# A change to a kernel

A Trainium2 kernel in Tile. Each change is traced through the code before it is run; then its result is given, and at the end why.

## The inputs

From the reference program:

~~~python
D_MODEL = 1024
BATCH = 1
SEQ = 1024
DEPTH = 1
DEC_BATCH = 1
DEC_SEQ = 32
PAST_LEN = 512
CHUNK = 64
MIX_WIDTH = D_MODEL
GLA_WIDTH = MIX_WIDTH // 2
GLA_HEADS = 4
GLA_DV = GLA_WIDTH // GLA_HEADS
GLA_DK = GLA_DV // 2
GLA_KEY_WIDTH = GLA_HEADS * GLA_DK
GLA_RANK = 16
GLA_GATE_TEMP = 16.0
GMLP_WIDTH = MIX_WIDTH - GLA_WIDTH
GMLP_GROUPS = 4
GMLP_GROUP_DIM = GMLP_WIDTH // GMLP_GROUPS
GMLP_CHUNK = 128
D_FF = 4 * D_MODEL
N_IN = 2 * GLA_KEY_WIDTH + 2 * GLA_WIDTH + GLA_RANK + 2 * GMLP_WIDTH
DN_ALPHA = (2 * DEPTH) ** 0.25
DN_BETA = (8 * DEPTH) ** -0.25
LN_EPS = 1e-5
RMS_EPS = 1e-6
kernel_name = "hybrid_gla_gmlp_streaming_encoder_step"
_first_inputs = setup_inputs
_narrow_inputs = setup_inputs
~~~

The reference program's inputs, by name, type and shape:

~~~text
x_prompt: float32 [1, 1024, 1024]
x_sample: float32 [1, 32, 1024]
state_gla: float32 [1, 1, 4, 64, 128]
c_prompt: float32 [1, 1024]
c_sample: float32 [1, 1024]
ln_in_g: float32 [1024]
ln_in_b: float32 [1024]
w_ada: float32 [1, 1024, 6144]
b_ada: float32 [1, 6144]
w_in: float32 [1, 1024, 2576]
w_gate2: float32 [1, 16, 256]
b_gate2: float32 [1, 256]
gla_norm_g: float32 [1, 128]
gmlp_ln_g: float32 [1, 512]
gmlp_ln_b: float32 [1, 512]
w_spatial: float32 [1, 4, 128, 128]
b_spatial: float32 [1, 4, 128]
w_o: float32 [1, 1024, 1024]
b_o: float32 [1, 1024]
ln1_g: float32 [1, 1024]
ln1_b: float32 [1, 1024]
w_up: float32 [1, 1024, 4096]
b_up: float32 [1, 4096]
w_down: float32 [1, 4096, 1024]
b_down: float32 [1, 1024]
ln2_g: float32 [1, 1024]
ln2_b: float32 [1, 1024]
~~~

## The kernel

This version passes the check below. Parts that the changes do not touch are left out, as marked.

~~~python
import math
from contextlib import ExitStack
import numpy as np
import concourse.bacc as _bacc
import concourse.bass as bass
import concourse.tile as tile
from concourse import mybir
from concourse.bass_utils import run_bass_kernel_spmd as _run
F32 = mybir.dt.float32
F32R = mybir.dt.float32r
U32 = mybir.dt.uint32
AF = mybir.ActivationFunctionType
ALU = mybir.AluOpType
AX = mybir.AxisListType
PSUM = bass.MemoryType.PSUM
DRAM = bass.MemoryType.DRAM
P = 128
D = 1024
T = 1056
KT = 8
ALPHA = 2.0 ** 0.25
LN_EPS = 1e-5
RMS_EPS = 1e-6
GCLAMP = -640.0
RSH = 2.0 ** -16
BLK = [(0, 384), (384, 384), (768, 288)]
WIN = [[(0, 128, 0), (128, 128, 0), (256, 128, 0)],
       [(0, 128, 0), (128, 128, 0), (256, 128, 0)],
       [(0, 128, 0), (128, 128, 0), (256, 32, 1)]]
# ... lines 30 to 37 left out
U_Q, U_K, U_R, U_ZU, U_V, U_ZV, U_O, U_UP, U_DN, U_ADA = 0, 2, 4, 8, 12, 16, 20, 28, 60, 92
# ... lines 39 to 41 left out
        self.now = 0.0
        self.streams = []
    def add(self, gen, prio):
        s = [prio, self.now, gen, None]
        self.streams.append(s)
        self.streams.sort(key=lambda x: x[0])
        return s
# ... lines 49 to 74 left out
def cost(n):
    return max(n / 2.4, 106.0) + 2.0
def build(tc, io):
    nc = tc.nc
    V, S, G, PE, DM = nc.vector, nc.scalar, nc.gpsimd, nc.tensor, nc.sync
    order = Order()
    ctx = ExitStack()
    with ctx:
# ... lines 83 to 89 stand in the diff
        bufs_of = {"t1": 2, "tmp": 2}
        def mm():
            return cur["ps"].tile([P, 512], F32, tag="mm", name="mm", bufs=cur["mm"])
        pv = cst.tile([P, NPV], F32, name="pv")
        DM.dma_start(pv, io["pv"])
# ... lines 95 to 100 left out
        def col(name, k, n=1):
            o = PV[name][0]
            return pv[:, o + k:o + k + n]
        def colb(ap, w):
            return ap.rearrange("p (k o) -> p k o", o=1).to_broadcast([P, w, 2])
        def bc2(name, k=0, w=None):
# ... lines 107 to 114 stand in the diff
            def ahead(self, nl, ns):
                while len(self.raw) < min(nl, len(self.us)) or len(self.hl) < min(ns, len(self.us)):
                    if len(self.raw) - len(self.hl) < 2 and len(self.raw) < min(nl, len(self.us)):
                        st = wp.tile([P, 1024], F32, tag="wst", name="wst", bufs=2)
                        DM.dma_start(st, io["w"][self.us[len(self.raw)]])
                        self.raw.append(st)
                    else:
                        hl = wp.tile([P, 2, 1024], F32R, tag="whl", name="whl", bufs=3)
                        split(hl, self.raw[len(self.hl)])
                        self.hl.append(hl)
            def get(self, u, n=1):
                assert self.us[self.i] == u, (self.us[self.i], u)
                r0 = self.i
                self.i += n
                self.ahead(r0 + 5, r0 + 3)
                return self.hl[r0:self.i] if n > 1 else self.hl[r0]
# ... lines 131 to 135 left out
        def ada_half(pt, h, units):
            for k in range(KT):
                g = k % 4
                PE.matmul(pt[32 * g:32 * g + 32, 256 * h:256 * h + 256], sc[:, k],
                          units[k // 4][:, 256 * (k % 4):256 * (k % 4) + 256],
                          start=(k < 4), stop=(k >= 4), tile_position=(0, 32 * g))
        def ada_ev(pt, pool, bufs):
            ev = pool.tile([P, 512], F32, tag="ge", name="adaev", bufs=bufs)
            V.tensor_copy(ev, pt)
            return ev
        def ada_fin(ev, t0s):
            tp = mm()
            for t in range(4):
                PE.transpose(tp[:, 128 * t:128 * t + 128], ev[:, 128 * t:128 * t + 128], ident)
            tv = tp.rearrange("p (t g c) -> p t c g", t=4, g=4)
            for h, t0 in enumerate(t0s):
                dst = mod[:, t0:t0 + 2, :]
                V.tensor_reduce(dst, tv[:, 2 * h:2 * h + 2, 0:2, :], AX.X, ALU.add)
                V.tensor_tensor(dst, dst, bc2("b_ada", t0, 2), ALU.add)
        def modc(c, k=0, w=8):
# ... lines 156 to 168 stand in the diff
            V.tensor_scalar(nb[:n], mv[:n, 0:1], rs[:n], -1.0, ALU.mult, ALU.mult)
            return rs, nb
        def turn(tiles, b, k):
            pt = mm()
            for (off, n, _), t in zip(WIN[b], tiles):
# ... lines 174 to 184 left out
        PASS = ((0, 0), (0, 1), (1, 0))
        def fm_mm(pt, hl, act, n, korder, done):
            ks = list(korder)
            for i, k in enumerate(ks):
                for j, (a, b_) in enumerate(PASS):
                    PE.matmul(pt[:, :n], hl[:, a, 128 * k:128 * k + 128], act[:, b_, k, :n],
                              start=(i == 0 and j == 0), stop=(i == 7 and j == 2))
                if i % 2 == 1:
                    if i == 7:
                        done(pt)
# ... lines 195 to 216 stand in the diff
                            S.activation(ge[:, :n], pt[:, :n], func)
# ... lines 218 to 226 stand in the diff
        for g in range(7):
            main_units += [U_DN + 4 * g, U_UP + 4 * g + 4, U_DN + 4 * g + 1, U_UP + 4 * g + 5,
                           U_DN + 4 * g + 2, U_DN + 4 * g + 3, U_UP + 4 * g + 6, U_UP + 4 * g + 7]
        main_units += [U_DN + 28 + dp for dp in range(4)] * 3
# ... lines 231 to 237 stand in the diff
                sent[0] = max(sent[0], order.now) + nbytes / 290.0
                at[key] = sent[0] + 3000.0
            def load_x(b, wi, t):
                off, n, _ = WIN[b][wi]
                s0 = BLK[b][0] + off
                DM.dma_start(t[:n], io["x"][s0:s0 + n])
# ... lines 244 to 253 stand in the diff
            f2 = actp.tile([P, 2, 1024], F32, tag="fm2", name="st2")
            stage = [f0[:, i] for i in range(3)] + [f1[:, i] for i in range(3)] + [f2[:, i] for i in range(2)]
            for _ in range(3):
                t = wp.tile([P, 2, 1024], F32, tag="whl", name="wst2", bufs=3)
                stage += [t[:, 0], t[:, 1]]
            ua, zraw, zvw = [], [], []
            def load_ada(kp):
                r = []
                for i, (cb, j) in enumerate(((4 + kp, 0), (4 + kp, 1), (kp, 0), (kp, 1))):
                    if not stage:
                        f = actp.tile([P, 2, 1024], F32, tag="fm0", name="st3")
                        stage.extend([f[:, 0], f[:, 1]])
                    t = stage.pop(0)
                    DM.dma_start(t, io["w"][U_ADA + 2 * cb + j])
                    r.append(t)
                ua.append(r)
                loaded(("ada", kp), 4 * 524288)
            def load_zv(i):
                st = wp.tile([P, 1024], F32, tag="wst", name="wst", bufs=2)
                DM.dma_start(st, io["w"][U_ZV + i])
                zraw.append(st)
# ... lines 275 to 321 stand in the diff
                zvw.append(hl)
# ... lines 323 to 344 stand in the diff
                for g in range(4):
                    PE.matmul(pt[:, 128 * g:128 * g + 128], ones, wsT[:, g], start=True, stop=True)
                for g in range(4):
                    V.scalar_tensor_tensor(spb[:, g], pt[:, 128 * g:128 * g + 128], col("gmlp_ln_b", g), spb[:, g],
                                           ALU.mult, ALU.add)
            def zv_rows(pt, b, off, n, c):
# ... lines 351 to 365 stand in the diff
                              start=True, stop=True)
# ... lines 367 to 436 stand in the diff
            wgl = pb.tile([P, KT, 16], F32, name="wgl")
            wg2 = pb.tile([96, 256], F32, name="wg2")
            wgr = pb.tile([P, KT, 32], F32R, name="wgr")
            msk = pb.tile([P, 4, 32], U32, name="msk")
# ... lines 441 to 456 left out
            def act(*a, **k):
                with tc.issue_after(exp_set[0]):
                    S.activation(*a, **k)
# ... lines 460 to 470 left out
                return pb.tile([P, 384], F32, tag="tmp", name=name, bufs=2)
# ... lines 472 to 510 left out
            def gate(pr):
                p = pr.p
                for b in range(3):
                    n = BLK[b][1]
                    yield lambda: prs[0].elem + prs[1].elem >= 3 * (3 * p + b - 1)
                    pt = mm()
                    r = slice(32 * b, 32 * b + 32)
                    PE.matmul(pt[:, :n], wg2[r, 128 * p:128 * p + 128], glr[r, :n], start=True, stop=True,
                              tile_position=(32 * b, 0))
                    e = tmp384("e")
                    bg = col("b_gate2", p)
                    S.activation(e[:, :n], pt[:, :n], AF.Abs, bias=bg)
                    act(e[:, :n], e[:, :n], AF.Exp, scale=-1.0)
                    act(e[:, :n], e[:, :n], AF.Ln, bias=cb_[:, 0:1])
                    g = tmp384("g")
                    V.tensor_scalar(g[:, :n], pt[:, :n], bg, 0.0, ALU.add, ALU.min)
                    V.tensor_tensor(g[:, :n], g[:, :n], e[:, :n], ALU.subtract)
# ... lines 528 to 542 stand in the diff
            R16 = 1.0 / 16.0
            LV = (64, 32, 16, 8, 4)
# ... lines 545 to 551 stand in the diff
                el = pb.tile([P, 1], F32, tag="el", name="el", bufs=2)
                last = bb[:, w - 1:w]
                G.tensor_tensor(x[:, 2, :w], last.to_broadcast([P, w]), bb, ALU.subtract)
                zs = [z[:, i, :w].rearrange("p (n h s) -> p n h s", h=2, s=LV[i]) for i in range(5) if i >= l0]
                hv = lambda t, s: t.rearrange("p (n h s) -> p n h s", h=2, s=s)
                for i in range(l0, 5):
                    s = LV[i]
                    zz, bv, nn = zs[i - l0], hv(bb, s), w // (2 * s)
# ... lines 560 to 566 stand in the diff
                act(z[:, l0:5, :w], z[:, l0:5, :w], AF.Exp, scale=R16)
                V.tensor_tensor(x[:, 0, :w], x[:, 0, :w], q, ALU.mult)
                V.tensor_tensor(x[:, 1, :w], x[:, 1, :w], k, ALU.mult)
                for i in range(l0, 5):
                    s = LV[i]
                    zz = zs[i - l0]
                    V.tensor_tensor(zz[:, :, 1], zz[:, :, 1], hv(q, s)[:, :, 1], ALU.mult)
                    V.tensor_tensor(zz[:, :, 0], zz[:, :, 0], hv(k, s)[:, :, 0], ALU.mult)
                G.tensor_tensor(x[:, 2, :w], x[:, 2, :w], k, ALU.mult)
# ... lines 576 to 582 stand in the diff
                gw = wcount[0]
                wcount[0] += 1
                att, cmp = att_t[gw % 2], cmp_t[gw % 2]
                gt = psb.tile([P, 2, 512], F32, tag="g", name="gt", bufs=1)
                for hd in range(2):
                    r = slice(64 * hd, 64 * hd + 64)
                    for li in range(4):
                        kz, qz = (z[:, li + 2], z[:, li + 2]) if li < 3 else (x[:, 1], x[:, 0])
                        for g in range(w // 32):
                            cs = slice(32 * g, 32 * g + 32)
# ... lines 593 to 603 left out
                ks = pb.tile([P, 128], F32, tag="ks", name="ks", bufs=2)
# ... lines 605 to 616 left out
            def outp(pr, b, wi, zx, ak, o):
# ... lines 618 to 621 left out
                st = pr.st[c]
                first = (c == 0 and b == 0 and wi == 0)
                ds = mm()
# ... lines 625 to 627 left out
                for hd in range(2):
                    ov = o[hd][:, off:off + w]
                    r = slice(64 * hd, 64 * hd + 64)
                    if not first:
# ... lines 632 to 640 stand in the diff
            def gla_norm(pr, b, obs):
                n = BLK[b][1]
                sqs = []
# ... lines 644 to 665 left out
            def gla(pr):
                nxt = None
                for b in range(3):
                    o = [psb.tile([P, 512], F32, tag="o", name="o", bufs=2) for _ in range(2)]
                    for wi in range(3):
# ... lines 671 to 675 left out
                        w = WIN[b][wi][1]
                        ak = gram(pr, b, wi, zx)
                        j = 3 * b + wi + 1
                        yield (2700 if w == 128 else 1700), 200
# ... lines 680 to 686 stand in the diff
                            obs = []
                            for hd in range(2):
                                ob = pb.tile([P, 384], F32, tag="ob", name="ob", bufs=2)
                                S.copy(ob[:, :n], o[hd][:, :n])
# ... lines 691 to 695 left out
            def ada_stream():
                for i in range(8):
                    cb = (8, 10, 16, 18, 12, 14, 20, 22)[i]
                    pt = mm()
                    for h in range(2):
# ... lines 701 to 707 left out
                        if h == 1:
                            ev = ada_ev(pt, pb, 1)
# ... lines 710 to 713 left out
                    yield 450, 0
            G1, G2, gb1, a2, c2, c3 = (vec(n) for n in ("G1", "G2", "gb1", "a2", "c2", "c3"))
            ag1 = cst.tile([P, KT], F32, name="ag1")
# ... lines 717 to 722 stand in the diff
                V.tensor_scalar(G2, modc(5), 1.0, None, ALU.add)
                V.tensor_tensor(c3, G2, bc2("b_down"), ALU.mult)
                V.scalar_tensor_tensor(c3, bc2("ln1_b"), ALPHA, c3, ALU.mult, ALU.add)
                V.tensor_scalar(ag1, col("ln1_g", 0, 8), ALPHA, None, ALU.mult)
            mhl, y = [None] * 3, [None] * 3
            KO = (4, 5, 6, 7, 0, 1, 2, 3)
            def mix_split(b):
# ... lines 730 to 752 stand in the diff
                consts_b()
                yield from proj_act(U_R, range(4), AF.Silu, pb, "tmp")
                exp_set.append(tc.keep_in_program_order(S.preload_act_table_set("natural_log_exp_and_others")).ins)
                yield from proj_glr()
                order.add(gate(prs[0]), 1)
                yield from proj_qk(prs[0], "k")
# ... lines 759 to 774 stand in the diff
            order.run(m)
        with tc.tile_pool(name="pd", bufs=1, reuse_waits="tile") as pd, \
                tc.tile_pool(name="psd", bufs=1, space=PSUM, reuse_waits="tile") as psd:
            cur["ps"], cur["mm"] = psd, 8
            bufs_of["tmp"] = 3
            h2, acc = [None] * 3, [None] * 3
            def to_rows(src, off, n):
                pts = []
                for hf in range(2):
                    pt = mm()
# ... lines 785 to 799 stand in the diff
                accb = actp.tile([P, KT, BLK[b][1]], F32, tag=f"fm{b}", name=f"acc{b}")
                for k in range(KT):
                    pt = turn(tl, b, k)
# ... lines 803 to 810 stand in the diff
            def up_tile(hl, m, f, b):
                s0, n = BLK[b]
                def done(pt):
                    t = pd.tile([P, 384], F32, tag="tmp", name="rl", bufs=3)
# ... lines 815 to 820 left out
            def new_f():
                return pd.tile([P, 2, T], F32R, tag="f", name="f", bufs=6)
# ... lines 823 to 828 left out
            def down(g, dp, fs, bs):
                hl = wu.get(U_DN + 4 * g + dp)
                for b in bs:
                    s0, n = BLK[b]
                    for dd in range(2):
                        pt = mm()
                        for kk in range(4):
                            for j, (a, c_) in enumerate(PASS):
                                o_ = 512 * dd + 128 * kk
                                PE.matmul(pt[:, :n], hl[:, a, o_:o_ + 128], fs[kk][:, c_, s0:s0 + n],
                                          start=(kk == 0 and j == 0), stop=(kk == 3 and j == 2))
                        m = 2 * dp + dd
                        for off, w, c in SEG[b]:
# ... lines 842 to 871 stand in the diff
                    for dp in range(4):
                        yield from down(g, dp, fs, (0, 1, 2))
                        if dp < 2:
                            yield from up(4 * g + 4 + dp, nx)
# ... lines 876 to 886 stand in the diff
                    last = order.add(norm2(b), 0)
                yield lambda: last not in order.streams
            m = order.add(main_d(), 6)
            order.run(m)
def _np(a):
    return np.asarray(a)
# ... lines 893 to 899 left out
        j, per = w.shape[1] // width, 1024 // width
# ... lines 901 to 908 left out
    for n, (_, w) in PV.items():
# ... lines 910 to 920 left out
def kernel(**i):
# ... lines 922 to 924 left out
    ins = {
# ... lines 926 to 931 left out
        "gmlp_g": f(_np(i["gmlp_ln_g"])),
        "gmlp_b": f(_np(i["gmlp_ln_b"])),
        "b_sp": f(_np(i["b_spatial"]).reshape(1, 512)),
        "wsT": f(_np(i["w_spatial"])[0].transpose(2, 0, 1)),
# ... lines 936 to 941 stand in the diff
    outs = {"y_p": (1024, D), "y_s": (32, D), "st_p": (256, 128), "st_s": (256, 128), "v_s": (32, 512)}
    nc = _bacc.Bacc("TRN2", target_bir_lowering=False, num_devices=1)
    io, arrays = {}, {}
    for n, a in ins.items():
        arrays[f"in_{n}_dram"] = a
        io[n] = nc.dram_tensor(f"in_{n}_dram", a.shape, mybir.dt.from_np(a.dtype), kind="ExternalInput").ap()
    for k, (n, s) in enumerate(outs.items()):
        io[n] = nc.dram_tensor(f"out_{k}_dram", s, F32, kind="ExternalOutput").ap()
# ... lines 950 to 955 left out
~~~

## The check

Each version is built for the chip and then run in the instruction-level simulator with its race detector on. The run must end, and the outputs must be finite and agree with the reference within bounds. A version can fail by a data race, a semaphore race, a deadlock, NaN or inf, wrong values, a read of memory that it has not written, or a refusal by the build. The simulator fills memory that was never written with NaN and refuses most reads of bytes that still belong to an earlier tile. Tile gives a tile its slot at its first write; tiles of one tag take their slots in the order in which the code first writes them, while other ready work may be reordered; a deadlock over slots is found when the kernel is built.

## Change 1, to the kernel above

~~~diff
--- before.py
+++ after.py
@@ -83,7 +83,6 @@
         ctx.enter_context(tc.manual_schedule(engines={mybir.EngineType.PE}))
         cst = ctx.enter_context(tc.tile_pool(name="cst", bufs=1))
         actp = ctx.enter_context(tc.tile_pool(name="actp", bufs=1))
-        dram = ctx.enter_context(tc.tile_pool(name="dram", bufs=1, space=DRAM))
         sm = ctx.enter_context(tc.tile_pool(name="sm", bufs=4))
         wp = ctx.enter_context(tc.tile_pool(name="wp", bufs=1))
         cur = {}
@@ -107,8 +106,9 @@
             w = w or PV[name][1]
             return colb(col(name, k, w), w)
         def split(hl, st):
-            S.copy(hl[:, 0], st)
-            V.tensor_tensor(hl[:, 1], st, hl[:, 0].bitcast(F32), ALU.subtract)
+            for r in (slice(0, 512), slice(512, 1024)):
+                S.copy(hl[:, 0, r], st[:, r])
+                V.tensor_tensor(hl[:, 1, r], st[:, r], hl[:, 0, r].bitcast(F32), ALU.subtract)
         class Units:
             def __init__(self, us):
                 self.us, self.raw, self.hl, self.i = us, [], [], 0
@@ -156,13 +156,14 @@
             return mod[:, 8 * c + k:8 * c + k + w, :]
         def vec(name):
             return cst.tile([P, KT, 2], F32, name=name)
-        def row_stats(src, n):
+        def row_stats(src, n, mv=None, rs=None):
             st = sm.tile([P, 2, 6], F32, tag="bst", name="bst")
             for i, s_ in enumerate(src):
                 V.bn_stats(st[:n, i], s_)
-            mv = sm.tile([P, 2], F32, tag="mv", name="mv")
+            if mv is None:
+                mv = sm.tile([P, 2], F32, tag="mv", name="mv")
+                rs = sm.tile([P, 1], F32, tag="rs", name="rs")
             V.bn_aggr(mv[:n], st[:n, :len(src)])
-            rs = sm.tile([P, 1], F32, tag="rs", name="rs")
             G.tensor_scalar(rs[:n], mv[:n, 1:2], LN_EPS, None, ALU.add)
             G.tensor_tensor(rs[:n], rs[:n], mhalf[:n], ALU.pow)
             nb = sm.tile([P, 1], F32, tag="nb", name="nb")
@@ -195,22 +196,26 @@
                     yield 6 * cost(n), 0
         def fm_tile(hl, act, n, done, korder=range(KT)):
             yield from fm_mm(mm(), hl, act, n, korder, done)
-        def tm_part(pt, hls, act, off, n, width, ks):
+        def tm_part(pt, hls, act, off, n, width, ks, passes=PASS):
             per = 1024 // width
-            for k in ks:
-                hl, kk = hls[k // per], k % per
-                for j, (a, b_) in enumerate(PASS):
-                    PE.matmul(pt[:n, :width], act[:, a, k, off:off + n],
-                              hl[:, b_, width * kk:width * kk + width],
-                              start=(k == 0 and j == 0), stop=(k == 7 and j == 2))
+            for ps in (PASS[:2], PASS[2:]):
+                for k in ks:
+                    hl, kk = hls[k // per], k % per
+                    for a, b_ in ps:
+                        if (a, b_) in passes:
+                            PE.matmul(pt[:n, :width], act[:, a, k, off:off + n],
+                                      hl[:, b_, width * kk:width * kk + width],
+                                      start=(k == 0 and a + b_ == 0), stop=(k == 7 and a == 1))
         hT = [actp.tile([P, 2, KT, BLK[b][1]], F32R, tag=f"act{b}", name=f"hT{b}") for b in range(3)]
         mix = [None] * 3
-        base = dram.tile([KT, P, T], F32, name="base")
-        def proj_act(u0, ms, func, pool, tag):
+        xmv, xrs = cst.tile([P, 9, 2], F32, name="xmv"), cst.tile([P, 9], F32, name="xrs")
+        def proj_act(u0, ms, func, pool, tag, alloc=mm, ready=None):
             for m in ms:
                 hl = wu.get(u0 + m)
                 for b in range(3):
                     n = BLK[b][1]
+                    if ready:
+                        yield lambda: ready(b)
                     def done(pt):
                         if func == AF.Gelu:
                             ge = pool.tile([P, 384], F32, tag=tag, name="gu", bufs=bufs_of[tag])
@@ -218,9 +223,7 @@
                             V.tensor_tensor(mix[b][:, 4 + m], mix[b][:, 4 + m], ge[:, :n], ALU.mult)
                         else:
                             S.activation(mix[b][:, m], pt[:, :n], func)
-                    yield from fm_tile(hl, hT[b], n, done)
-        a1, c1 = vec("a1"), vec("c1")
-        ag, ab = cst.tile([P, KT], F32, name="ag"), cst.tile([P, KT], F32, name="ab")
+                    yield from fm_mm(alloc(), hl, hT[b], n, range(KT), done)
         main_units = ([U_ZU + m for m in range(4)] + [U_R + m for m in range(4)]
                       + [U_K, U_Q, U_V, U_V + 1, U_K + 1, U_Q + 1, U_V + 2, U_V + 3]
                       + [U_O + m for m in range(8)] * 3 + [U_UP + m for m in range(4)])
@@ -231,7 +234,8 @@
         wu = Units(main_units)
         with tc.tile_pool(name="pa", bufs=1, reuse_waits="tile") as pa, \
                 tc.tile_pool(name="psa", bufs=1, space=PSUM, reuse_waits="tile") as psa:
-            cur["ps"], cur["mm"] = psa, 8
+            cur["ps"], cur["mm"] = psa, 3
+            a1, c1 = (pa.tile([P, KT, 2], F32, name=n) for n in ("a1", "c1"))
             xs, at = {}, {}
             sent = [0.0]
             def loaded(key, nbytes):
@@ -244,10 +248,11 @@
                 xs[b, wi] = t
                 loaded(("x", b, wi), n * 4096)
             def x_tile():
-                return pa.tile([P, D], F32, tag="x", name="x", bufs=5)
+                return pa.tile([P, D], F32, tag="x", name="x", bufs=6)
             def norm_x(b, wi):
                 n, t = WIN[b][wi][1], xs[b, wi]
-                rs, nb = row_stats([t[:n, 0:512], t[:n, 512:1024]], n)
+                w = 3 * b + wi
+                rs, nb = row_stats([t[:n, 0:512], t[:n, 512:1024]], n, xmv[:, w], xrs[:, w:w + 1])
                 S.activation(t[:n], t[:n], AF.Identity, scale=rs[:n], bias=nb[:n])
             f0 = actp.tile([P, 3, 1024], F32, tag="fm0", name="st0")
             f1 = actp.tile([P, 3, 1024], F32, tag="fm1", name="st1")
@@ -275,47 +280,40 @@
                 loaded(("zv", i), 524288)
             wsT = pa.tile([P, 4, 128], F32, name="wsT")
             tril = pa.tile([P, 128], F32, name="tril")
-            gl_g = pa.tile([P, 512], F32, name="gl_g")
-            gl_b = pa.tile([P, 512], F32, name="gl_b")
             spb = pa.tile([P, 4, 128], F32, name="spb")
+            def load_consts():
+                DM.dma_start(wsT, io["wsT"])
+                DM.dma_start(tril, io["trilT"])
+                DM.dma_start(spb, io["b_sp"].to_broadcast([P, 512]).rearrange("p (g i) -> p g i", g=4))
+            x2 = []
+            def load_xw(b, wi):
+                if (b, wi) in ((2, 0), (2, 1)):
+                    if not x2:
+                        x2.append(actp.tile([P, 2, 1024], F32, tag="fm2", name="x2"))
+                    load_x(b, wi, x2[0][:, wi])
+                else:
+                    load_x(b, wi, x_tile())
+            loads = {"x": lambda b, wi: load_xw(int(b), int(wi)), "a": lambda kp: load_ada(int(kp)),
+                     "z": lambda i: load_zv(int(i)), "c": load_consts}
+            DPLAN = "x00 x01 x02 a0 z0 x10 x11 x12 z1 a1 z2 a2 z3 a3 c x20 x21 x22"
             with tc.manual_schedule(engines={mybir.EngineType.SP}):
-                for wi in range(3):
-                    load_x(0, wi, x_tile())
-                load_ada(0)
-                load_zv(0)
-                load_ada(1)
-                load_zv(1)
-                load_ada(2)
-                load_x(1, 0, x_tile())
-                load_zv(2)
-                load_ada(3)
-                load_x(1, 1, x_tile())
-                load_zv(3)
-                for i, (a_, b_) in enumerate((((1, 2), (2, 0)), ((2, 1), (2, 2)))):
-                    t = wp.tile([P, 2, 1024], F32, tag="whl", name="xw", bufs=3)
-                    load_x(*a_, t[:, 0])
-                    if i == 0:
-                        DM.dma_start(wsT, io["wsT"])
-                        DM.dma_start(tril, io["trilT"])
-                        DM.dma_start(spb, io["b_sp"].to_broadcast([P, 512]).rearrange("p (g i) -> p g i", g=4))
-                    load_x(*b_, t[:, 1])
-                DM.dma_start(gl_g[:32], io["gmlp_g"].to_broadcast([32, 512]))
-                DM.dma_start(gl_b[:32], io["gmlp_b"].to_broadcast([32, 512]))
-            V.tensor_scalar(ag, col("ln_in_g", 0, 8), ALPHA, None, ALU.mult)
-            V.tensor_scalar(ab, col("ln_in_b", 0, 8), ALPHA, None, ALU.mult)
+                for s in DPLAN.split():
+                    loads[s[0]](*s[1:])
             hk = [0, 0, 0]
-            def ada_first(kp):
-                pt = mm()
-                ada_half(pt, 0, ua[kp][0:2])
-                ada_half(pt, 1, ua[kp][2:4])
-                return ada_ev(pt, pa, 3)
-            def ada_first2(kp, ev):
-                ada_fin(ev, (8 + 2 * kp, 2 * kp))
+            ada_pt = {}
+            def ada_first(kp, h):
+                if h == 0:
+                    ada_pt[kp] = mm()
+                ada_half(ada_pt[kp], h, ua[kp][2 * h:2 * h + 2])
+                if h == 1:
+                    ada_pt[kp] = ada_ev(ada_pt[kp], pa, 3)
+            def ada_first2(kp):
+                ada_fin(ada_pt.pop(kp), (8 + 2 * kp, 2 * kp))
                 k = 2 * kp
                 r = slice(k, k + 2)
                 V.scalar_tensor_tensor(a1[:, r], modc(1, k, 2), 1.0, bc2("ln_in_g", k, 2), ALU.add, ALU.mult)
                 V.scalar_tensor_tensor(c1[:, r], modc(1, k, 2), 1.0, bc2("ln_in_b", k, 2), ALU.add, ALU.mult)
-                V.tensor_tensor(c1[:, r], c1[:, r], modc(0, k, 2), ALU.add)
+                mod_ins[kp] = V.tensor_tensor(c1[:, r], c1[:, r], modc(0, k, 2), ALU.add).ins
             def split_zv(i):
                 hl = pa.tile([P, 2, 1024], F32R, tag="zvw", name="zvw", bufs=4)
                 split(hl, zraw[i])
@@ -323,22 +321,13 @@
             def turn_x(b, k):
                 return turn([xs[b, wi] for wi in range(3)], b, k)
             def to_h(b, k, pt):
-                n_ = BLK[b][1]
                 tmp = pa.tile([P, 384], F32, tag="t1", name="t1", bufs=2)
                 split_affine(hT[b], pt, k, b, a1, c1, tmp)
-                bs = pa.tile([P, 384], F32, tag="bs", name="bs", bufs=2)
-                S.activation(bs[:, :n_], pt[:, :n_], AF.Identity, scale=ag[:, k:k + 1], bias=ab[:, k:k + 1])
-                DM.dma_start(base[k, :, BLK[b][0]:BLK[b][0] + n_], bs[:, :n_])
             def to_h_stream(b):
                 for k in range(KT):
                     to_h(b, k, turn_x(b, k))
                     yield 3 * 110, 900
                     hk[b] = k + 1
-            mixed = [0]
-            def mix_tiles():
-                if not mixed[0]:
-                    mixed[0] = 1
-                    mix[:] = [actp.tile([P, KT, BLK[b][1]], F32, tag=f"fm{b}", name=f"mix{b}") for b in range(3)]
             def spatial_consts():
                 V.tensor_tensor(wsT, wsT, tril.rearrange("p (o i) -> p o i", o=1).to_broadcast([P, 4, 128]), ALU.mult)
                 pt = mm()
@@ -351,15 +340,19 @@
                 ge = pa.tile([P, 512], F32, tag="ge", name="ge", bufs=3)
                 S.activation(ge[:n], pt[:n], AF.Gelu)
                 rs, nb = row_stats([ge[:n]], n)
-                V.tensor_scalar(ge[:n], ge[:n], rs[:n], nb[:n], ALU.mult, ALU.add)
+                S.activation(ge[:n], ge[:n], AF.Identity, scale=rs[:n], bias=nb[:n])
                 if c:
                     vo = pa.tile([P, 512], F32, tag="ge", name="vo", bufs=3)
-                    G.tensor_tensor(vo[:n], ge[:n], gl_g[:n], ALU.mult)
-                    G.tensor_tensor(vo[:n], vo[:n], gl_b[:n], ALU.add)
+                    gl = pa.tile([P, 2, 512], F32, tag="x", name="gl", bufs=6)
+                    DM.dma_start(gl[:32, 0], io["gmlp_g"].to_broadcast([32, 512]))
+                    DM.dma_start(gl[:32, 1], io["gmlp_b"].to_broadcast([32, 512]))
+                    G.tensor_tensor(vo[:n], ge[:n], gl[:n, 0], ALU.mult)
+                    G.tensor_tensor(vo[:n], vo[:n], gl[:n, 1], ALU.add)
                     DM.dma_start(io["v_s"], vo[:n])
                 return ge
             def zv_mix(ge, b, off, n):
-                mix_tiles()
+                if mix[b] is None:
+                    mix[b] = actp.tile([P, KT, BLK[b][1]], F32, tag=f"fm{b}", name=f"mix{b}")
                 sp = mm()
                 for g in range(4):
                     PE.matmul(sp[:, 128 * g:128 * g + n], ge[:n, 128 * g:128 * g + 128], wsT[:n, g, :n],
@@ -367,70 +360,74 @@
                 for g in range(4):
                     V.scalar_tensor_tensor(mix[b][:, 4 + g, off:off + n], sp[:, 128 * g:128 * g + n],
                                            col("gmlp_ln_g", g), spb[:, g, :n], ALU.mult, ALU.add)
-            spat = [0]
+            spat, rows = [0], [0]
             def zv_tail(pt, b, wi):
                 off, n, c = WIN[b][wi]
+                yield lambda: rows[0] < spat[0] + 2 + (c == 0)
+                if b == 0:
+                    yield 0, 8000
+                rows[0] += 1
                 ge = zv_rows(pt, b, off, n, c)
-                yield 0, 5000
+                yield 0, 6000
                 zv_mix(ge, b, off, n)
                 yield 900, 0
                 spat[0] += 1
+            zp = {}
+            def zp_tile():
+                return psa.tile([P, 512], F32, tag="zp", name="zp", bufs=5)
+            def zvk(b, k, wis):
+                for ps in (PASS[:2], PASS[2:]):
+                    for wi in wis:
+                        tm_part(zp[b, wi], zvw, hT[b], 128 * wi, 128, 512, (k,), ps)
+            def to_h_now(b, k):
+                to_h(b, k, turn_x(b, k))
+                hk[b] = k + 1
+            mod_ins = {}
+            def norm_after(b, wi):
+                if b != "0":
+                    with tc.issue_after(mod_ins[{"1": 0, "2": 3 if wi == "2" else 2}[b]]):
+                        norm_x(int(b), int(wi))
+                else:
+                    norm_x(int(b), int(wi))
+            steps = {"N": norm_after, "S": lambda i: split_zv(int(i)),
+                     "A": lambda kp, h: ada_first(int(kp), int(h)), "F": lambda kp: ada_first2(int(kp)),
+                     "T": lambda b, k: to_h_now(int(b), int(k)),
+                     "Z": lambda b, k: zvk(int(b), int(k), range(2 if b == "1" else 3)),
+                     "C": lambda: spatial_consts()}
+            PPLAN = "N00 N01 N02 A00 A01 S0 F0 T00 T01 N10 N11 N12 Z00 Z01 T10 T11 A10 A11 S1 Z10 F1 T02 T03 Z11 Z02 T12 T13 Z03 A20 A21 S2 Z12 F2 T04 T05 Z13 Z04 T14 T15 Z05 N20 N21 A30 A31 S3 Z14 F3 T06 T07 Z15 N22 Z06 T16 T17 Z07 C"
             def zv_main():
-                zp = [mm() for _ in range(3)]
-                def zv0(k, wis=range(3)):
-                    for wi in wis:
-                        tm_part(zp[wi], zvw, hT[0], 128 * wi, 128, 512, (k,))
                 for wi in range(3):
-                    norm_x(0, wi)
-                ev = ada_first(0)
-                pts = [turn_x(0, k) for k in range(2)]
-                split_zv(0)
-                ada_first2(0, ev)
-                to_h(0, 0, pts[0])
-                to_h(0, 1, pts[1])
-                for kp in range(1, 4):
-                    ev = ada_first(kp)
-                    split_zv(kp)
-                    zv0(2 * kp - 2)
-                    ada_first2(kp, ev)
-                    for k in (2 * kp, 2 * kp + 1):
-                        to_h(0, k, turn_x(0, k))
-                    zv0(2 * kp - 1)
-                    if kp > 1:
-                        norm_x(1, kp - 2)
-                norm_x(1, 2)
-                spatial_consts()
-                zv0(6)
-                order.now = 45000.0
-                order.add(to_h_stream(1), 2)
+                    zp[0, wi] = zp_tile()
+                for wi in range(2):
+                    zp[1, wi] = zp_tile()
+                for s in PPLAN.split():
+                    steps[s[0]](*s[1:])
+                order.now = 48000.0
                 for wi in range(3):
-                    zv0(7, (wi,))
-                    order.add(zv_tail(zp[wi], 0, wi), 1)
-                    yield 3 * cost(512), 0
-                for b in (1, 2):
-                    for wi, (off, n, c) in enumerate(WIN[b]):
-                        if b == 1 and wi == 1:
-                            for w2 in range(3):
-                                norm_x(2, w2)
-                        if b == 1 and wi == 2:
-                            order.add(to_h_stream(2), 2)
-                        pt = mm()
-                        for k in range(0, KT, 2):
-                            yield lambda: hk[b] > k + 1
-                            tm_part(pt, zvw, hT[b], off, n, 512, (k, k + 1))
-                            if k == 6:
-                                order.add(zv_tail(pt, b, wi), 1)
-                            yield 6 * cost(512), 0
-                yield lambda: spat[0] >= 7
-                yield from proj_act(U_ZU, (0,), AF.Gelu, pa, "t1")
-                yield lambda: spat[0] == 9
+                    order.add(zv_tail(zp[0, wi], 0, wi), 1)
+                for wi in range(2):
+                    zvk(1, 6, (wi,))
+                    zvk(1, 7, (wi,))
+                    order.add(zv_tail(zp[1, wi], 1, wi), 1)
+                    yield 6 * cost(512), 0
+                order.add(to_h_stream(2), 2)
+                for b, wi in ((1, 2), (2, 0), (2, 1), (2, 2)):
+                    off, n, _ = WIN[b][wi]
+                    pt = zp_tile()
+                    for k in range(0, KT, 2):
+                        yield lambda: hk[b] > k + 1
+                        tm_part(pt, zvw, hT[b], off, n, 512, (k, k + 1))
+                        if k == 6:
+                            order.add(zv_tail(pt, b, wi), 1)
+                        yield 6 * cost(512), 0
+                yield lambda: spat[0] == 9 and zu0 not in order.streams
             def prefetch():
                 yield lambda: hk[2] == 8
                 wu.ahead(2, 2)
             m = order.add(zv_main(), 5)
             order.add(prefetch(), 3)
+            zu0 = order.add(proj_act(U_ZU, (0,), AF.Gelu, pa, "t1", zp_tile, lambda b: spat[0] >= 3 * b + 3), 6)
             order.run(m)
-            mix_tiles()
         with tc.tile_pool(name="pb", bufs=1, reuse_waits="tile") as pb, \
                 tc.tile_pool(name="psb", bufs=1, space=PSUM, reuse_waits="tile") as psb:
             cur["ps"], cur["mm"] = psb, 4
@@ -528,15 +525,12 @@
                     bb = pb.tile([P, 384], F32, tag="b", name="b", bufs=4)
                     for off, w, _ in WIN[b]:
                         V.tensor_tensor_scan(bb[:, off:off + w], ones[:, :w], g[:, off:off + w], 0.0, ALU.mult, ALU.add)
-                    dd = pb.tile([P, 2, 384], F32, tag="dd", name="dd", bufs=2)
-                    gv = g[:, :n].rearrange("p (n s) -> p n s", s=4)
-                    dv = [dd[:, i, :n].rearrange("p (n s) -> p n s", s=4) for i in range(2)]
-                    V.tensor_scalar(g[:, :n], g[:, :n], GCLAMP, None, ALU.max)
-                    G.tensor_tensor(dv[0][:, :, 1:2], gv[:, :, 1:2], gv[:, :, 1:2], ALU.subtract)
-                    G.tensor_scalar(dv[0][:, :, 0:1], gv[:, :, 1:2], -1.0, None, ALU.mult)
-                    G.tensor_scalar(dv[0][:, :, 2:3], gv[:, :, 2:3], 1.0, None, ALU.mult)
-                    G.tensor_tensor(dv[0][:, :, 3:4], gv[:, :, 2:3], gv[:, :, 3:4], ALU.add)
-                    G.tensor_scalar(dd[:, 1, :n], dd[:, 0, :n], -1.0, None, ALU.mult)
+                    dd = pb.tile([P, 384], F32, tag="dd", name="dd", bufs=2)
+                    dv = dd[:, :n].rearrange("p (n s) -> p n s", s=4)
+                    V.tensor_scalar(dd[:, :n], g[:, :n], GCLAMP, None, ALU.max)
+                    V.tensor_tensor(dv[:, :, 3:4], dv[:, :, 2:3], dv[:, :, 3:4], ALU.add)
+                    V.tensor_scalar(dv[:, :, 0:1], dv[:, :, 1:2], -1.0, None, ALU.mult)
+                    V.tensor_tensor(dv[:, :, 1:2], dv[:, :, 1:2], dv[:, :, 1:2], ALU.subtract)
                     pr.b.append(bb)
                     pr.dd.append(dd)
                     yield 4 * cost(n), 0
@@ -545,7 +539,7 @@
             def elem(pr, b, wi):
                 off, w, _ = WIN[b][wi]
                 cs = slice(off, off + w)
-                q, k, bb, dd = pr.q[b][:, cs], pr.k[b][:, cs], pr.b[b][:, cs], pr.dd[b][:, :, cs]
+                q, k, bb, dd = pr.q[b][:, cs], pr.k[b][:, cs], pr.b[b][:, cs], pr.dd[b][:, cs]
                 l0 = 0 if w == 128 else 2
                 z = pb.tile([P, 5, 128], F32, tag="z", name="z", bufs=2)
                 x = pb.tile([P, 4, 128], F32, tag="xx", name="xx", bufs=2)
@@ -560,7 +554,8 @@
                     pvt = bv[:, :, 0, s - 1:s].to_broadcast([P, nn, s])
                     G.tensor_tensor(zz[:, :, 1], bv[:, :, 1], pvt, ALU.subtract)
                     G.tensor_tensor(zz[:, :, 0], pvt, bv[:, :, 0], ALU.subtract)
-                act(x[:, 0:2, :w], dd, AF.Exp, scale=R16)
+                act(x[:, 0, :w], dd, AF.Exp, scale=R16)
+                act(x[:, 1, :w], dd, AF.Exp, scale=-R16)
                 act(x[:, 2, :w], x[:, 2, :w], AF.Exp, scale=R16)
                 act(x[:, 3, :w], bb, AF.Exp, scale=R16)
                 act(el, last, AF.Exp, scale=R16)
@@ -576,7 +571,7 @@
                 G.tensor_tensor(x[:, 3, :w], x[:, 3, :w], q, ALU.mult)
                 pr.elem += 1
                 return z, x, el
-            wcount = [0]
+            wcount, anchor = [0], [None]
             def gram(pr, b, wi, zx):
                 off, w, c = WIN[b][wi]
                 z, x, el = zx
@@ -632,9 +627,9 @@
                         PE.matmul(ov, st[r], x[r, 3, :w], start=True, stop=False, tile_position=(64 * hd, 0))
                     PE.matmul(ov, vt[:w, 128 * hd:128 * hd + 128], att[:w, hd, :w], start=first, stop=True)
                 if first:
-                    V.tensor_copy(st, ds[:, :128])
+                    anchor[0] = V.tensor_copy(st, ds[:, :128]).ins
                 else:
-                    V.scalar_tensor_tensor(st, st, el, ds[:, :128], ALU.mult, ALU.add)
+                    anchor[0] = V.scalar_tensor_tensor(st, st, el, ds[:, :128], ALU.mult, ALU.add).ins
                 if c == 1 or (b == 2 and wi == 1):
                     DM.dma_start(io["st_s" if c else "st_p"][128 * pr.p:128 * pr.p + 128], st)
                 pr.out += 1
@@ -680,7 +675,7 @@
                         if j < 9:
                             yield lambda: len(pr.dd) > j // 3 and len(pr.q) > j // 3 and len(pr.v) > j
                             nxt = elem(pr, j // 3, j % 3)
-                        yield 0, 2500
+                        yield 0, 3500
                         outp(pr, b, wi, zx, ak, o)
                         if wi == 2:
                             n = BLK[b][1]
@@ -717,6 +712,7 @@
             def mod_vectors():
                 V.tensor_scalar(G1, modc(2), 1.0, None, ALU.add)
                 V.tensor_tensor(gb1, G1, bc2("b_o"), ALU.mult)
+                V.scalar_tensor_tensor(gb1, bc2("ln_in_b"), ALPHA, gb1, ALU.mult, ALU.add)
                 V.scalar_tensor_tensor(a2, modc(4), 1.0, bc2("ln1_g"), ALU.add, ALU.mult)
                 V.scalar_tensor_tensor(c2, modc(4), 1.0, bc2("ln1_b"), ALU.add, ALU.mult)
                 V.tensor_tensor(c2, c2, modc(3), ALU.add)
@@ -730,23 +726,21 @@
                 yield lambda: prs[1].normed > b
                 t = actp.tile([P, 2, KT, BLK[b][1]], F32R, tag=f"act{b}", name=f"mhl{b}")
                 for k in KO:
-                    S.copy(t[:, 0, k], mix[b][:, k])
-                    V.tensor_tensor(t[:, 1, k], mix[b][:, k], t[:, 0, k].bitcast(F32), ALU.subtract)
+                    with tc.issue_after(anchor[0]) if b > 1 else ExitStack():
+                        S.copy(t[:, 0, k], mix[b][:, k])
+                        (G if k % 2 else V).tensor_tensor(t[:, 1, k], mix[b][:, k], t[:, 0, k].bitcast(F32), ALU.subtract)
                     yield 0, 500
                 mhl[b] = t
                 y[b] = actp.tile([P, KT, BLK[b][1]], F32, tag=f"fm{b}", name=f"y{b}")
-            def out_proj(b, pool):
+            def out_proj(b):
                 yield lambda: mhl[b] is not None
-                s0, n = BLK[b]
+                n = BLK[b][1]
                 for m in range(KT):
                     hl = wu.get(U_O + m)
-                    bt = pool.tile([P, 384], F32, tag="tmp", name="bt", bufs=bufs_of["tmp"])
-                    DM.dma_start(bt[:, :n], base[m, :, s0:s0 + n])
                     def done(pt):
                         for off, w, c in SEG[b]:
                             S.activation(y[b][:, m, off:off + w], pt[:, off:off + w], AF.Identity,
                                          scale=G1[:, m, c:c + 1], bias=gb1[:, m, c:c + 1])
-                        G.tensor_tensor(y[b][:, m], y[b][:, m], bt[:, :n], ALU.add)
                     yield from fm_tile(hl, mhl[b], n, done, KO)
             def main_b():
                 yield from proj_act(U_ZU, (1, 2, 3), AF.Gelu, pb, "tmp")
@@ -759,16 +753,16 @@
                 yield from proj_qk(prs[0], "q")
                 order.add(gla(prs[0]), 2)
                 yield from proj_v(prs[0])
+                order.add(gate(prs[1]), 1)
                 yield from proj_qk(prs[1], "k")
                 yield from proj_qk(prs[1], "q")
-                order.add(gate(prs[1]), 1)
                 g1 = order.add(gla(prs[1]), 3)
                 yield from proj_v(prs[1])
                 yield lambda: ada_done[0] == 8
                 mod_vectors()
                 for b in range(3):
                     order.add(mix_split(b), 4)
-                yield from out_proj(0, pb)
+                yield from out_proj(0)
                 yield lambda: mhl[2] is not None
             m = order.add(main_b(), 6)
             order.add(ada_stream(), 5)
@@ -785,15 +779,34 @@
                     for kk in range(4):
                         PE.transpose(pt[:n, 128 * kk:128 * kk + 128], src[:, 4 * hf + kk, off:off + n], ident)
                     pts.append(pt)
-                rs, nb = row_stats([pt[:n] for pt in pts], n)
-                t = pd.tile([P, D], F32, tag="row", name="row", bufs=4)
-                for hf in range(2):
-                    S.activation(t[:n, 512 * hf:512 * hf + 512], pts[hf][:n], AF.Identity, scale=rs[:n], bias=nb[:n])
-                return t
+                return pts
+            def row():
+                return pd.tile([P, D], F32, tag="row", name="row", bufs=4)
+            ging = pd.tile([P, 2, D], F32, tag="f", name="ging", bufs=6)[:, 0]
+            DM.dma_start(ging, io["ln_in_g"].to_broadcast([P, D]))
+            G.tensor_scalar(ging, ging, ALPHA, None, ALU.mult)
+            xr = {}
+            def x_rows(b):
+                if b:
+                    yield lambda: h2[b - 1] is not None
+                xr[b] = []
+                for wi, (off, n, _) in enumerate(WIN[b]):
+                    t, s0 = row(), BLK[b][0] + off
+                    DM.dma_start(t[:n], io["x"][s0:s0 + n])
+                    G.tensor_scalar(t[:n], t[:n], xmv[:n, 3 * b + wi, 0:1], None, ALU.subtract)
+                    G.tensor_tensor(t[:n], t[:n], ging[:n], ALU.mult)
+                    xr[b].append(t)
             def norm1(b):
-                tl = []
-                for off, n, _ in WIN[b]:
-                    tl.append(to_rows(y[b], off, n))
+                yield lambda: len(xr.get(b, ())) == 3
+                tl = xr[b]
+                for wi, (off, n, _) in enumerate(WIN[b]):
+                    pts, t = to_rows(y[b], off, n), tl[wi]
+                    hv = [t[:n, 0:512], t[:n, 512:1024]]
+                    for hf in range(2):
+                        V.scalar_tensor_tensor(hv[hf], hv[hf], xrs[:n, 3 * b + wi:3 * b + wi + 1], pts[hf][:n],
+                                               ALU.mult, ALU.add)
+                    rs, nb = row_stats(hv, n)
+                    S.activation(t[:n], t[:n], AF.Identity, scale=rs[:n], bias=nb[:n])
                     yield 900, 3000
                 yield 0, 2500
                 h2b = actp.tile([P, 2, KT, BLK[b][1]], F32R, tag=f"act{b}", name=f"h2{b}")
@@ -803,8 +816,12 @@
                     tmp = pd.tile([P, 384], F32, tag="tmp", name="t2", bufs=3)
                     split_affine(h2b, pt, k, b, a2, c2, tmp)
                     for off, w, c in SEG[b]:
-                        V.tensor_scalar(accb[:, k, off:off + w], pt[:, off:off + w], ag1[:, k:k + 1],
-                                        c3[:, k, c:c + 1], ALU.mult, ALU.add)
+                        if k % 2:
+                            S.activation(accb[:, k, off:off + w], pt[:, off:off + w], AF.Identity,
+                                         scale=ag1[:, k:k + 1], bias=c3[:, k, c:c + 1])
+                        else:
+                            V.tensor_scalar(accb[:, k, off:off + w], pt[:, off:off + w], ag1[:, k:k + 1],
+                                            c3[:, k, c:c + 1], ALU.mult, ALU.add)
                     yield 3 * 115, 900
                 yield 0, 1000
                 h2[b], acc[b] = h2b, accb
@@ -842,30 +859,38 @@
                             ac = acc[b][:, m, off:off + w]
                             V.scalar_tensor_tensor(ac, pt[:, off:off + w], G2[:, m, c:c + 1], ac, ALU.mult, ALU.add)
                         yield 12 * cost(n), 0
-            rows = {}
+            l2 = []
             def norm2(b):
                 for off, n, c in WIN[b]:
-                    t = to_rows(acc[b], off, n)
-                    V.tensor_tensor(t[:n], t[:n], rows["g"][:n], ALU.mult)
-                    G.tensor_tensor(t[:n], t[:n], rows["b"][:n], ALU.add)
+                    pts = to_rows(acc[b], off, n)
+                    rs, nb = row_stats([pt[:n] for pt in pts], n)
+                    t = row()
+                    for hf in range(2):
+                        S.activation(t[:n, 512 * hf:512 * hf + 512], pts[hf][:n], AF.Identity, scale=rs[:n],
+                                     bias=nb[:n])
+                    V.tensor_tensor(t[:n], t[:n], l2[0][:n, 0], ALU.mult)
+                    G.tensor_tensor(t[:n], t[:n], l2[0][:n, 1], ALU.add)
                     s0 = BLK[b][0] + off
                     DM.dma_start(io["y_s"] if c else io["y_p"][s0:s0 + n], t[:n])
                     yield 900, 1000
             def main_d():
+                for b in range(3):
+                    order.add(x_rows(b), 0)
+                yield lambda: 0 in xr
                 order.add(norm1(0), 0)
-                yield from out_proj(1, pd)
+                yield from out_proj(1)
                 order.add(norm1(1), 0)
-                yield from out_proj(2, pd)
+                yield from out_proj(2)
                 order.add(norm1(2), 0)
                 fs = []
-                first = [(hl, m, new_f()) for m, hl in enumerate(wu.get(U_UP, 2))]
+                first = [(hl, m, new_f()) for m, hl in enumerate(wu.get(U_UP, 3))]
                 for t in first:
                     for b in range(2):
                         yield from up_tile(*t, b)
                 for t in first:
                     yield from up_tile(*t, 2)
                     fs.append(t[2])
-                for m in range(2, 4):
+                for m in range(3, 4):
                     yield from up(m, fs)
                 for g in range(7):
                     nx = []
@@ -876,11 +901,10 @@
                     for j in range(2):
                         yield from up(4 * g + 6 + j, nx)
                     fs = nx
-                    if g == 5:
-                        for n in "gb":
-                            rows[n] = pd.tile([P, D], F32, tag="row", name="l2" + n, bufs=4)
-                            DM.dma_start(rows[n], io["ln2_" + n].to_broadcast([P, D]))
                 last = None
+                l2.append(pd.tile([P, 2, D], F32, tag="f", name="l2", bufs=6))
+                for j, n in enumerate("gb"):
+                    DM.dma_start(l2[0][:, j], io["ln2_" + n].to_broadcast([P, D]))
                 for b in range(3):
                     for dp in range(4):
                         yield from down(7, dp, fs, (b,))
@@ -936,6 +960,7 @@
         "trilT": f(np.triu(np.ones((128, 128), np.float32))),
         "msk": _masks(),
         "state": f(_np(i["state_gla"]).reshape(256, 128)),
+        "ln_in_g": f(_np(i["ln_in_g"]).reshape(1, D)),
         "ln2_g": f(_np(i["ln2_g"])),
         "ln2_b": f(_np(i["ln2_b"])),
     }
~~~

### Trace

1. Hunks in order.
- DRAM pool and `base` dropped.
- `split` works in two 512-column halves.
- `row_stats` takes caller-owned `mv`, `rs`.
- `tm_part` groups its passes and re-derives start and stop.
- `xmv`, `xrs` go in `cst`; `proj_act` gains `alloc`, `ready`; `a1`, `c1` go to `pa`.
- psa: `mm` 8 to 3, new tag `zp` 5.
- Tag `x` 5 to 6; windows (2,0), (2,1) load into `fm2`; `gl` is in tag `x`.
- Loads follow DPLAN, first compute follows PPLAN.
- `zv_tail` counts `rows`; `mix[b]` is made on demand; `zu0` runs as a stream.
- `dd` is one row; second Exp uses `-R16`.
- `anchor`, G splits in `mix_split`, `gate(prs[1])` earlier, delay 3500.
- `out_proj` loses the base add; `gb1` gains ALPHA*ln_in_b.
- pd: `ging` and `l2` in tag `f`, x reloaded into `row`; `wu.get(U_UP, 3)`.

2. PSUM banks. psa holds 3 + 5 = 8 tiles of 512 fp32, one 2 KiB bank each, exactly the eight banks the Trainium skill's PSUM page gives. `ada_pt` lives only from `A k 0` to the adjacent `A k 1`. No other `mm` tile is held over PE work.

3. Accumulation flags. `start=(k == 0 and a + b_ == 0)` is true only for pass (0,0) at k=0; `stop` only for (1,0) at k=7. With ks=(6,7) the order is (0,0),(0,1) for 6 and 7, then (1,0) for 6, then 7: stop is last. `zvk` calls with `ps` filtered, so the three passes occur once each. By the PSUM page a first matmul clears its bank's bits; each `zp` tile owns a bank, so interleaving five groups is safe.

4. PPLAN dependencies. Z00 and Z01 follow S0, T00, T01. Z10 follows T10; Z11 follows T11. Z02 follows S1, T02. Z12 follows T12; Z04 follows S2, T04; Z14 follows T14 with zvw[2]; Z06 follows S3, T06; Z15 follows T15. T1k with k=2,3 follow F1, 4,5 follow F2, 6,7 follow F3. `mod_ins[0]`, `[2]`, `[3]` are set by F0, F2, F3, before N10, N20, N22. No missing key or unwritten hT.

5. SP order against slots. Stages: 3+3+2+6 = 14, loads need 16; a3 takes the last two `whl` halves, then `st3` on `fm0`, free after A00/A01. z2 waits for S0, z3 for S1. x20 goes to `fm2`, waiting for `f2`, read by A10/A11. x22 is the seventh `x` tile and waits for T07, which needs a3, earlier on SP. N22 stands after T07. No cycle. `gl` waits for another x tile whose turns are done.

6. Could `zp` deadlock? Index 5, window (1,2), needs a freed bank. Its first matmul comes near 50.6 us of `order.now`. `zv_tail(1,0)` has b=1, so it skips the 8000 delay and its Gelu is emitted near 49 us, into a free `ge`. Tile allocates from a pool of free slots, so that bank serves. The next uses (1,1)'s bank. Later ones use the b=0 tiles, whose Gelus are emitted near 57.6 us and need `ge` slots released by mixes (1,0), (1,1), about 55.3 and 56.6 us. Window (2,1) starts after 60 us, so those mixes precede it on PE.

7. The `rows` gate: the three b=0 tails test it while rows is 0 and then sleep, so outstanding rows (rows less spat) can reach 4 against `ge` bufs=3. Does that hang? `ge` number i needs mix i-3, and mixes are emitted in row order, each row plus 6000, so every needed mix precedes on PE. For c=1 the test is spat+2: one outstanding, plus `ge` and `vo`, equals 3. This closes.

8. `ready` is `spat[0] >= 3 * b + 3`, a count, while mixes come as (1,0), (1,1), then b=0. Can `zu0` multiply `mix[0][:, 4]` before windows (0,1), (0,2) are written? spat reaches 3 after the first b=0 mix. The b=0 mixes are all due at about 63.6 us with priority 1; `zu0` has priority 6, and `done` runs only in its fourth group, some 3 us later. So all three mixes are traced first. For b=1, tail (1,2) is queued ahead of (2,0), so six mixes include it. b=2 needs 9. The scheduler's body is left out, so this closes on priorities and times, narrowly.

9. `zu0` calls `wu.get` and splits into `whl` at its first step, which comes after main's first yield, hence after all of PPLAN, so the `wst2` readers are traced. The `wu.ahead(2, 2)` of `prefetch` waits for `hk[2] == 8`, so it too comes after all of PPLAN.

10. Mix tiles. `mix[2]` on `fm2` is made in a b=2 tail, after `hk[2]` is 8 and x2's turns are traced. All three exist when spat is 9.

11. Gate. From clamped d: d3=d2+d3, d0=-d1, then d1=0; d1 is read before it is zeroed. Values equal the old `dd[:, 0]`, and `scale=-R16` supplies the negated half. `dd` has 2 buffers; `gate(prs[1])` for b=0 still waits for elem >= 6, which releases the earlier two.

12. Residual. Old: G1*pt + G1*b_o + ALPHA*(xhat*g + b). New: `gb1` adds ALPHA*b; x rows hold (x-mean)*ALPHA*g; the V op multiplies by `xrs` and adds the transposed y. `xmv` and `xrs` are written at column 3b+wi by `norm_x` and read at that column. Each V op has one PSUM tensor input, as the PSUM page requires. G touches SBUF only.

13. pd slots. `row`: 3 tiles per block; `x_rows(1)` waits for `h2[0]`, set after all turns, so four slots serve. `f`: ging + 4 + 1 = 6; the next needs ging released, whose last reader in `x_rows(2)` precedes `h2[2]`, which the b=2 up tiles read. `l2` comes with four `f` tiles live. `ging` is 8192 B against 8448, so the tag does not grow.

14. `wu.get(U_UP, 3)`: the ahead count is r0+3 as before, and three `whl` slots hold them. `up(3)` splits into slots whose readers are all traced.

15. `mix_split` on G: all operands are in SBUF, output F32R. `anchor[0]` is set by every `outp`, before `prs[1].normed > 2`. The V edge points back to an already traced instruction, so no cycle.

16. Space. pa gains 4 KiB for `x` and loses 4 KiB of `gl_g`/`gl_b` and 3 KiB of `bs`; pb loses half of `dd`. No growth.

17. Nothing followed leads to a failure. The riskiest access is `zu0` reading `mix[0]` on a mere count, closed by `order.add(zv_tail(zp[0, wi], 0, wi), 1)` against priority 6. Next is the `zp` slot chain. The forecast is a pass.

Verdict before the run: it passes the check (chance of passing: 75 in 100).

### Result

The version passed the check.

## Why change 1 passed

A near version was refused by the build:

~~~text
ValueError: I-5274: Engine Pool is invalid for TensorScalarPtr instruction. Must be DVE. A scalar_tensor_tensor runs only on the Vector engine (DVE), and the compiler refuses the program. Use nc.vector.scalar_tensor_tensor
  line 975, in kernel: build(tc, io)
  line 913, in build: order.run(m)
  line 64, in run: r = next(best[2])
  line 796, in x_rows: G.scalar_tensor_tensor(t[:n], t[:n], xmv[:n, 3 * b + wi, 0:1], ging[:n], ALU.subtract, ALU.mult)
~~~

From that version to this one:

~~~diff
--- before.py
+++ after.py
@@ -794,5 +794,6 @@
                     t, s0 = row(), BLK[b][0] + off
                     DM.dma_start(t[:n], io["x"][s0:s0 + n])
-                    G.scalar_tensor_tensor(t[:n], t[:n], xmv[:n, 3 * b + wi, 0:1], ging[:n], ALU.subtract, ALU.mult)
+                    G.tensor_scalar(t[:n], t[:n], xmv[:n, 3 * b + wi, 0:1], None, ALU.subtract)
+                    G.tensor_tensor(t[:n], t[:n], ging[:n], ALU.mult)
                     xr[b].append(t)
             def norm1(b):
~~~

The likeliest place to break, as the near run shows, is the rebuilt residual in `x_rows`. The change drops the `base` round trip and recomputes ALPHA*g*(x - mean) on the Pool engine. The near version did this in one `G.scalar_tensor_tensor(...)`. The build refused it: "Engine Pool is invalid for TensorScalarPtr instruction. Must be DVE". That message is the deciding rule.

The passing version splits the step into `G.tensor_scalar(t[:n], t[:n], xmv[:n, 3 * b + wi, 0:1], None, ALU.subtract)` and `G.tensor_tensor(t[:n], t[:n], ging[:n], ALU.mult)`. Both are accepted, and all their operands are in SBUF, as the PSUM page requires of GpSimd. The fused form in `norm1`, `V.scalar_tensor_tensor(hv[hf], hv[hf], xrs..., pts[hf][:n], ...)`, is on the Vector engine and has a single PSUM tensor input.

The values hold too. `norm_x` writes `xmv` and `xrs` at column 3b+wi, and the same column is read here. `ging` carries ALPHA*g, `xrs` supplies the scale, and `gb1` gains ALPHA*`ln_in_b`.

The PSUM banks hold by count: 3 `mm` and 5 `zp` banks make 8. The wait of `zu0` on `spat[0] >= 3 * b + 3` is a count that does not name the windows, so for block 0 it also rests on the priorities and times of step 8.

The trace in hindsight. The forecast was right. Step 12 decides the residual, but its "G touches SBUF only" tests memory and not whether Pool may run each operation, the point on which the near version was refused. Step 5 is false in "read by A10/A11": `a0` takes stages 0 to 3 and `a1` takes 4 to 7, `f2` is stages 6 and 7, and h=1 reads `ua[1][2:4]`, so only A11 reads it. The conclusion about slots stands. Steps 6 to 9 rest on the scheduler body, which is left out. The pass settles those doubts for this kernel as built; on the chip it is not run.

To carry over. When a change moves arithmetic to Pool, check each instruction form as well as its memories: here the build refused `scalar_tensor_tensor` on Pool but took `tensor_scalar` followed by `tensor_tensor`.
